# Two transformer layers: three mixing branches, feed-forward and gated per-layer projection

A Trainium2 kernel in Tile, and a series of changes to it. Each change is traced through the code, then its result is given.

Each layer walks the list `UNITS`; every unit takes its weight chunks from `next_chunk`, which keeps up to three chunks loaded ahead through `raw`, `hi` and `lo` slots. Scalar and vector (or gpsimd) split each fp32 chunk into a high and a low part, and `rows` or `token_tiles` sums three products per weight into PSUM tiles of tag `d`. Attention and index work runs as generators in two task queues; `pump` steps them between the matmuls of a unit, paced by the modelled clock `self.T`, and their PSUM tiles use tags `tp` and `qk`. Data dependencies and slot releases are tracked by the scheduler, which may reorder ready instructions but fills the tiles of one tag in code order.

## The inputs

The reference program's inputs, by name, type and shape:

~~~text
x_prompt: float32 [1, 512, 1024]
x_sample: float32 [8, 16, 1024]
cache_b_k: float32 [2, 8, 512, 2, 64]
cache_b_v: float32 [2, 8, 512, 2, 64]
cache_b_kidx: float32 [2, 8, 512, 32]
cache_c_k: float32 [2, 8, 512, 8, 64]
cache_c_v: float32 [2, 8, 512, 8, 64]
p_prompt: float32 [2, 1, 512, 256]
p_sample: float32 [2, 8, 16, 256]
norm_mix: float32 [2, 1024]
w_in: float32 [2, 1024, 6696]
gate_bias: float32 [2, 3072]
a_vnorm: float32 [2, 512]
a_ws: float32 [2, 4, 128, 128]
a_bias: float32 [2, 4, 128]
b_qnorm: float32 [2, 64]
b_knorm: float32 [2, 64]
w_br_a: float32 [2, 512, 1024]
w_br_b: float32 [2, 512, 1024]
w_br_c: float32 [2, 512, 1024]
w_out: float32 [2, 1024, 1024]
norm_ffn: float32 [2, 1024]
w_ffn_in: float32 [2, 1024, 5632]
w_ffn_out: float32 [2, 2816, 1024]
norm_ple: float32 [2, 1024]
w_ple_gate: float32 [2, 1024, 1024]
w_ple_proj: float32 [2, 256, 1024]
~~~

## The kernel

This version passes the check below. Parts that the changes do not touch are left out, as marked.

~~~python
from contextlib import ExitStack
import numpy as np
import concourse.bass as bass
import concourse.bacc as bacc
import concourse.tile as tile
from concourse import mybir
F32 = mybir.dt.float32
F32R = mybir.dt.float32r
BF = mybir.dt.bfloat16
U32 = mybir.dt.uint32
AF = mybir.ActivationFunctionType
OP = mybir.AluOpType
AX = mybir.AxisListType
PSUM = bass.MemoryType.PSUM
L = 2
D = 1024
NP, NS = 512, 128
NT = NP + NS
HN = NT // 2
KD = D // 128
EPS = 1e-6
DFF = 2816
FGROUPS = (8, 8, 6)
PAST = 512
NW = 312
N_IQ, N_IK, N_IW, N_CV, N_BV, N_ALL = 0, 256, 288, 296, 808, 936
NK = PAST + 16
NB = 8
TOPK_P, TOPK_S = 128, 132
NEG = -1e30
INADM = -2e38
TAKEN = -3e38
SIGN = 0x80000000
COL = {}
# ... lines 35 to 39 left out
def _cols(name, first, n):
    return np.arange(COL[name] + first, COL[name] + first + n)
def _bq_cols(j):
    return np.concatenate([_cols("bq", 64 * j, 64), _cols("bq", 64 * (j + 4), 64)])
def _br_b_rows():
    return np.concatenate([np.r_[64 * j:64 * j + 64, 64 * (j + 4):64 * (j + 4) + 64] for j in range(4)])
def _chunk(w, ks, cols):
    return [(w, k, cols) for k in ks]
ORDER = ("cq0 ck0 av0 cq1 av1 ck1 cq2 au0 au1 ck2 cq3 au2 ck3 au3 "
         "bk0 bq0 ga0 ga1 bq1 ga2 bq2 ga3 ga4 bq3 ga5 ga6 ga7")
def layer_units():
    units = []
    def full(name, arg, w, cols):
        units.append((name, arg, [_chunk(w, range(KD), cols)]))
    def av(j):
        c = _cols("av", 256 * j, 256)
        units.append(("av", j, [_chunk("w_in", range(0, 4), c), _chunk("w_in", range(4, 8), c)]))
    def branch(b, c):
        ch = [_chunk("w_in", range(KD), _cols("g" + b, 128 * c, 128))]
        if c % 2 == 0:
            ch.append([("w_br_" + b, k, np.arange(128 * e, 128 * e + 128)) for e in (c, c + 1) for k in range(4)])
        units.append(("merge_" + b, c, ch))
    nb = np.concatenate([_cols("iq", 0, 256), _cols("ik", 0, 32), _cols("iw", 0, 8), _cols("cv", 0, 512), _cols("bv", 0, 128)])
    for j in range(3):
        c = nb[NW * j:NW * j + NW]
        units.append(("nb", j, [_chunk("w_in", r, c) for r in (range(0, 3), range(3, 6), range(6, 8))]))
    for u in ORDER.split():
        name, j = u[:2], int(u[2])
        if name == "av":
            av(j)
        elif name == "ga":
            branch("a", j)
        elif name == "bq":
            full("bq", j, "w_in", _bq_cols(j))
        else:
            full(name, j, "w_in", _cols(name, 128 * j, 128))
    for b in "cb":
        for c in range(KD):
            branch(b, c)
    for c in range(KD):
        full("out", c, "w_out", np.arange(128 * c, 128 * c + 128))
    m0 = 0
    for gi, n in enumerate(FGROUPS):
        for m in range(n):
            lo = 128 * (m0 + m)
            units.append(("ffn", (gi, m), [_chunk("w_ffn_in", range(KD), np.arange(lo, lo + 128)),
                                          _chunk("w_ffn_in", range(KD), np.arange(DFF + lo, DFF + lo + 128))]))
        for c in range(KD):
            units.append(("ffo", (gi, c), [_chunk("w_ffn_out", range(m0, m0 + n), np.arange(128 * c, 128 * c + 128))]))
        m0 += n
    for c in range(KD):
        ch = [_chunk("w_ple_gate", range(KD), np.arange(128 * c, 128 * c + 128))]
        if c % 4 == 0:
            ch.append([("w_ple_proj", k, np.arange(128 * e, 128 * e + 128)) for e in range(c, c + 4) for k in range(2)])
        units.append(("ple", c, ch))
    return units
UNITS = layer_units()
CHUNKS = [ch for u in UNITS for ch in u[2]]
NCH = len(CHUNKS)
CHW = [sum(len(c) for _, _, c in ch) for ch in CHUNKS]
C_ID, C_CM, C_ADM, C_CMS, C_T, C_BO, C_IND, C_PAR, C_N = 0, 128, 256, 384, 400, 416, 418, 426, 442
G_MIX, G_FFN, G_PLE, G_BIAS, G_Q, G_K, G_N = 0, 8, 16, 24, 48, 49, 50
def constants():
# ... lines 103 to 113 left out
    c[:, C_PAR:C_PAR + 8] = np.arange(8) % 2 == 0
    c[:, C_PAR + 8:C_PAR + 16] = np.arange(8) % 2 == 1
    return c
ND, NQ, NTP = 4, 1, 2
LAG, LOAD1, LOAD4, START = 1.2, 3.5, 8.0, 2.5
PAIRED = (("c", 0), ("c", 1), ("c", 2), ("c", 3), ("b", 0), ("b", 1), ("b", 2), ("b", 3), "bs")
LO_POOL = (18, 37)
def body(tc, A):
    nc = tc.nc
    with ExitStack() as ex:
        cst = ex.enter_context(tc.tile_pool(name="cst", bufs=1))
        big = ex.enter_context(tc.tile_pool(name="big", bufs=1))
        wp = ex.enter_context(tc.tile_pool(name="wp", bufs=3))
        wk = ex.enter_context(tc.tile_pool(name="wk", bufs=2))
        sm = ex.enter_context(tc.tile_pool(name="sm", bufs=4))
        ps = ex.enter_context(tc.tile_pool(name="ps", bufs=1, space=PSUM))
        K = Net(tc, A, cst, big, wp, wk, sm, ps)
        for l in range(L):
            K.layer(l)
class Task:
    def __init__(self, kind, gen, due):
        self.kind, self.gen, self.due, self.held, self.past = kind, gen, due, False, False
class Net:
    def __init__(self, tc, A, cst, big, wp, wk, sm, ps):
        nc = tc.nc
        self.tc, self.nc, self.A = tc, nc, A
        self.cst, self.big, self.wp, self.wk, self.sm, self.ps = cst, big, wp, wk, sm, ps
        self.con = con = cst.tile([128, C_N], F32, name="con")
        self.ident = con[:, C_ID:C_ID + 128]
        self.cmask = con[:, C_CM:C_CM + 128]
        self.adm = con[:, C_ADM:C_ADM + 128]
        self.gcol = []
        for l in range(L):
            g = cst.tile([128, G_N], F32, name=f"gcol{l}")
            (nc.gpsimd if l else nc.sync).dma_start(g, A["cols"][l])
            self.gcol.append(g)
        self.ones = cst.tile([128, 1], F32, name="ones")
        nc.vector.memset(self.ones, 1.0)
        self.zero = cst.tile([128, 1], F32, name="zero")
        nc.vector.memset(self.zero, 0.0)
        self.half = cst.tile([128, 16], F32, name="half")
        nc.vector.memset(self.half, -0.5)
        self.T, self.qk_free, self.tp_due = 0.0, 0.0, [0.0, 0.0]
        self.n_loaded = 0
        self.ready = []
        self.later = []
        self.x = big.tile([128, KD, NT], F32, tag="m20", name="x0")
        self.load_chunk(3, lambda k: nc.sync.dma_start(self.x[:, k], A["xT"][:, k]))
        nc.sync.dma_start(con, A["con"])
        for k in range(3, KD):
            if k in (3, 6):
                self.load_chunk()
            nc.sync.dma_start(self.x[:, k], A["xT"][:, k])
    def load_chunk(self, pieces=1, also=None):
        nc, i = self.nc, self.n_loaded
        self.n_loaded += 1
        w = CHW[i % NCH] // pieces
        raw = self.wp.tile([128, 1024], F32, tag="raw", name=f"raw{i}", bufs=2)
        hi = self.wp.tile([128, 1024], F32R, tag="hi", name=f"hi{i}")
        lo = self.wp.tile([128, 1024], F32R, tag="lo", name=f"lo{i}")
        low = nc.gpsimd if LO_POOL[0] <= i % NCH < LO_POOL[1] else nc.vector
        for p in range(pieces):
            c = slice(w * p, w * p + w)
            nc.sync.dma_start(raw[:, c], self.A["w"][i // NCH, i % NCH, :, c])
            if also:
                also(p)
            def split(c=c):
                nc.scalar.activation(hi[:, c], raw[:, c], AF.Copy)
                low.tensor_tensor(lo[:, c], raw[:, c], hi[:, c].bitcast(F32), op=OP.subtract)
            if p:
                self.later.append(split)
            else:
                split()
        self.ready.append((hi, lo))
    def next_chunk(self):
        while len(self.ready) < 3 and self.n_loaded < L * NCH:
            self.load_chunk()
        return self.ready.pop(0)
    def rows(self, ch, first, n, rh, rl, both=False):
        nc = self.nc
        pt = [self.ps.tile([128, 512], F32, tag="d", name="pd", bufs=ND) for _ in range(2)]
        hi, lo = ch
        def one(h, k):
            sl = slice(HN * h, HN * h + HN)
            ws = slice(128 * (first + k), 128 * (first + k) + 128)
            for i, (a, b) in enumerate(((hi, rh), (hi, rl), (lo, rh))):
                self.mm(pt[h][:, :HN], a[:, ws], b[:, k, sl], start=(k == 0 and i == 0), stop=(k == n - 1 and i == 2))
        for u in range(2 * n):
            one(u % 2, u // 2) if both else one(u // n, u % n)
            if u % 2 == 1 and u < 2 * n - 1:
                self.pump()
        return pt
    def token_tiles(self, ch, width, spec, xh, xl):
        nc = self.nc
        for t in range(5):
            pt = self.ps.tile([128, 512], F32, tag="d", name="pn", bufs=ND)
            i = 0
            for (hi, lo), ks in zip(ch, spec):
                for kk, k in enumerate(ks):
                    ws = slice(width * kk, width * kk + width)
                    xt = slice(128 * t, 128 * t + 128)
                    for a, b in ((xh, hi), (xl, hi), (xh, lo)):
                        self.mm(pt[:, :width], a[:, k, xt], b[:, ws], start=(i == 0), stop=(i == 3 * KD - 1))
                        i += 1
                    if i in (9, 18):
# ... lines 219 to 221 left out
    def mm(self, out, a, b, start=True, stop=True):
        n, m = b.free_size(), a.free_size()
        self.T += (0.0075 + 0.00044 * n if a.dtype == F32R else 2 * max(0.112, 0.00084 * n) * (0.5 if m <= 64 else 1))
        self.nc.tensor.matmul(out, a, b, start=start, stop=stop)
    def split(self, hi, lo, src):
        self.nc.scalar.activation(hi, src, AF.Copy)
        self.nc.vector.tensor_tensor(lo, src, hi.bitcast(F32), op=OP.subtract)
    def transpose(self, out, src):
        self.T += 0.11
        self.nc.tensor.transpose(out, src, self.ident)
    def tp(self, name):
        self.tp_due = [self.tp_due[1], self.T + 1.0]
        return self.ps.tile([128, 512], F32, tag="tp", name=name, bufs=NTP)
    def qk2(self, name):
        return self.ps.tile([128, 2, 512], F32, tag="qk", name=name, bufs=NQ)
    def pair(self, pool, tags):
        return [pool.tile([128, KD, NT], F32R, tag=t, name=t, bufs=1) for t in tags]
    def norm(self, x, g0, xh, xl):
        nc, gl = self.nc, self.gl
        acc = self.wk.tile([128, NT], F32, tag="t", name="nacc")
        for k in range(KD):
            if self.later:
                self.later.pop(0)()
            if k == 0:
                sq = acc
            elif k % 2:
                sq = self.wk.tile([128, NT], F32, tag="t2", name="nsq", bufs=1)
            else:
                sq = self.wk.tile([128, NT], F32, tag="t", name="nsq")
            g = gl[:, g0 + k:g0 + k + 1]
            nc.scalar.activation(xh[:, k], x[:, k], AF.Copy, scale=g)
            nc.vector.scalar_tensor_tensor(xl[:, k], x[:, k], g, xh[:, k].bitcast(F32), op0=OP.mult, op1=OP.subtract)
            nc.scalar.activation(sq, x[:, k], AF.Square)
            if k:
                nc.vector.tensor_tensor(acc, acc, sq, op=OP.add)
        cs = self.tp("cs")
        for t in range(5):
            self.mm(cs[:, t:t + 1], acc[:, 128 * t:128 * t + 128], self.ones, start=True, stop=True)
        rsc = self.sm.tile([128, 5], F32, tag="rsc", name="rsc")
        nc.vector.tensor_scalar(rsc, cs[:, :5], 1.0 / D, EPS, op0=OP.mult, op1=OP.add)
        nc.gpsimd.tensor_tensor(rsc, rsc, self.half[:, :5], op=OP.pow)
        self.rsc = rsc
        return xh, xl
    def spread_norm(self):
        nc, rsc = self.nc, self.rsc
        self.rs = rs = self.wk.tile([128, NT], F32, tag="rs", name="rs", bufs=1)
        b0, b1 = self.spread(lambda t: rsc[:, t:t + 1].to_broadcast([128, 128]))
        nc.scalar.activation(rs[:, :512], b0, AF.Copy)
        nc.scalar.activation(rs[:, 512:], b1[:, :128], AF.Copy)
    def spread(self, col):
        b0, b1 = self.tp("sp0"), self.tp("sp1")
        for t in range(5):
            o = b0[:, 128 * t:128 * t + 128] if t < 4 else b1[:, :128]
            self.mm(o, col(t), self.ident, start=True, stop=True)
        return b0, b1
    def scaled(self, pt, dst, n0=0):
        for h in range(2):
            sl = slice(HN * h, HN * h + HN)
            self.nc.vector.tensor_tensor(dst[:, sl], pt[h][:, :HN], self.rs[:, sl], op=OP.mult)
    def prompt_part(self, pt, dst, mul=1.0):
        rs = self.rs
        for p, sl in ((pt[0][:, :HN], slice(0, HN)), (pt[1][:, :NP - HN], slice(HN, NP))):
            self.nc.vector.scalar_tensor_tensor(dst[:, sl], p, mul, rs[:, sl], op0=OP.mult, op1=OP.mult)
    def layer(self, l):
# ... lines 286 to 294 left out
        self.at = phase.enter_context(self.tc.tile_pool(name=f"at{l}", bufs=2))
        for name, arg, chunks in UNITS:
            if name == "out" and arg == 0:
                phase.close()
                phase = ExitStack()
                self.at = phase.enter_context(self.tc.tile_pool(name=f"ff{l}", bufs=2))
# ... lines 301 to 305 left out
    def new_keys(self, wn, tag, heads, values, ot):
# ... lines 307 to 309 left out
        r = self.at.tile([128, 8, NB, 16], F32, tag=tag, name="nkr", bufs=1)
        nc.vector.tensor_tensor(r, p[:, :128].rearrange("p (h t) -> p h t", h=8)[:, :, None, :].to_broadcast([128, 8, NB, 16]),
                                self.con[:, C_IND:C_IND + 8][:, None, :, None].to_broadcast([128, 8, NB, 16]), op=OP.mult)
        yield LAG * 1.7
        av = self.tp("nka")
        for j in range(4):
            for s in range(2):
                self.mm(av[64 * s:64 * s + 64, 128 * j:128 * j + 128], values(j, s),
                                 r[:, heads(j, s)].rearrange("p b t -> p (b t)"), start=True, stop=True)
        nc.vector.tensor_tensor(ot, ot, av.rearrange("p (j n) -> p j n", j=4), op=OP.add)
    def batch_rows(self, b):
        t = self.at.tile([128, 8, 16], BF, tag="es", name="es", bufs=1)
        nc, con = self.nc, self.con
        nc.gpsimd.tensor_scalar(t, con[:, C_T:C_T + 16][:, None, :].to_broadcast([128, 8, 16]),
                                con[:, C_IND + b:C_IND + b + 1], None, op0=OP.mult)
        return t.rearrange("p h t -> p (h t)")
    def pump(self):
        if self.busy:
            return
        self.busy = True
        for q in (self.sc, self.si):
            going = True
            while going:
                going = False
                for i, t in enumerate(q[:2]):
                    if t.due <= self.T and (i == 0 or t.kind == q[0].kind and t.kind in PAIRED and q[0].past and not t.held):
                        self.step(q, t)
                        going = True
                        break
        self.busy = False
    def step(self, q, t):
        self.T = max(self.T, t.due)
        try:
            wait = next(t.gen)
        except StopIteration:
            q.remove(t)
            return
        t.held = isinstance(wait, tuple)
        t.past |= t.held
        t.due = self.T + (wait[0] if t.held else wait)
    def until(self, q, *names):
        while any(t.kind in names for t in q):
            self.step(q, q[0])
    def add(self, q, kind, gen):
        q.append(Task(kind, gen, self.T + START))
    def room(self, n):
        while self.T < sorted(self.tp_due)[n - 1]:
            yield sorted(self.tp_due)[n - 1] - self.T
    def logits_room(self, held):
        while self.T < self.qk_free:
            yield self.qk_free - self.T
        self.qk_free = self.T + held
    def u_nb(self, j, ch):
        nc, S, A, l = self.nc, self.S, self.A, self.l
        if j == 0:
            ib = self.at.tile([128, 5 * NW + 1024], F32, tag="oh", name="ib", bufs=1)
# ... lines 366 to 368 left out
            S["ikr"] = self.at.tile([128, 128], F32, tag="mbs", name="ikr", bufs=1)
            ir = self.at.tile([128, 1536], F32R, tag="ol", name="ir", bufs=1)
            S["kst"] = ir[:, 0:512]
            S["qst"] = ir[:, 512:].rearrange("p (h n) -> p h n", h=8)
            S["v4"] = self.at.tile([128, 640], F32, tag="v4", name="v4", bufs=1)
        v4 = S["v4"]
        c0 = NW * j
        for t, pt in self.token_tiles(ch, NW, (range(0, 3), range(3, 6), range(6, 8)), *self.mh):
            if j == 0:
                o = S["nat"][:, t]
            elif t < 4:
                o = self.wk.tile([128, NW], F32, tag="t2", name="nbt", bufs=1)
# ... lines 381 to 389 left out
    def vpair(self, first, m):
        vt = self.at.tile([128, 4, 128], F32, tag="vp" + m, name="vp", bufs=1)
        self.nc.sync.dma_start(vt, self.A["o_nb"][self.l, 0:4, :, first:first + 128].rearrange("t p n -> p t n"))
        return vt
    def u_av(self, j, ch):
        nc, S, l = self.nc, self.S, self.l
        if j == 0:
            va = self.big.tile([128, 5120], F32, tag="m20", name="va")
            S["v"] = va[:, :2560].rearrange("p (t n) -> p t n", t=5)
            S["au"] = va[:, 2560:].rearrange("p (g n) -> p g n", g=4)
            S["vss"] = self.sm.tile([128, 2, 5], F32, tag="vss", name="vss", bufs=1)
        v, vss = S["v"], S["vss"]
        for t, pt in self.token_tiles(ch, 256, (range(0, 4), range(4, 8)), *self.mh):
            cs = slice(256 * j, 256 * j + 256)
            nc.scalar.activation(v[:, t, cs], pt[:, :256], AF.Gelu_apprx_tanh, scale=self.rsc[:, t:t + 1])
            sq = self.wk.tile([128, 256], F32, tag="t2", name="vsq", bufs=1)
            nc.scalar.activation(sq, v[:, t, cs], AF.Square, accum_out=vss[:, j, t:t + 1])
        if j == 1:
            ws = self.at.tile([128, 2, 4, 128], F32, tag="bqbd", name="ws", bufs=1)
            nc.sync.dma_start(ws.rearrange("p a g n -> p (a g n)"), self.A["gm"][l, :, 0:1024])
            bias = self.at.tile([128, 4, 128], F32, tag="otb", name="gbias", bufs=1)
            nc.sync.dma_start(bias.rearrange("p g n -> p (g n)"), self.A["gm"][l, :, 1024:1536])
            vg = self.wk.tile([128, 512], F32, tag="t2", name="vgain", bufs=1)
            nc.sync.dma_start(vg, self.A["gm"][l, :, 1536:2048])
            S["ws"], S["bias"] = ws, bias
            rv = self.sm.tile([128, 5], F32, tag="rv", name="rv", bufs=1)
# ... lines 416 to 421 left out
    def u_au(self, g, ch):
# ... lines 423 to 433 left out
        t = self.wk.tile([128, NT], F32, tag="t", name="gmt")
# ... lines 435 to 440 left out
    def bdt(self, tag):
        t = self.at.tile([128, 1024], F32, tag=tag, name=tag, bufs=1)
        self.nc.gpsimd.memset(t, 0.0)
        return t
    def u_cq(self, j, ch):
        nc, S, rs = self.nc, self.S, self.rs
        if j == 0:
            S["cqbd"] = self.bdt("cqbd").rearrange("p (j b n) -> p j b n", j=4, b=NB)
            S["cks"] = self.at.tile([128, 4, 128], F32, tag="cks", name="cks", bufs=1)
        pt = self.rows(ch[0], 0, KD, *self.mh, both=(j == 0))
        z = self.wk.tile([128, NT], F32, tag="t", name="cqz")
# ... lines 452 to 460 left out
    def stack_q(self, z):
        nc = self.nc
        q = self.at.tile([128, 2, NP], F32R, tag="qs", name="qs")
        for s in range(2):
            a, b = slice(64 * s, 64 * s + 64), slice(64 - 64 * s, 128 - 64 * s)
            nc.scalar.activation(q[a, s], z[a, :NP], AF.Copy)
            nc.gpsimd.tensor_tensor(q[b, s], z[a, :NP], q[a, s].bitcast(F32), op=OP.subtract)
        return q
    def stack_k(self, z):
        nc = self.nc
        k = self.at.tile([128, 2, NP], F32R, tag="kst", name="ks", bufs=1)
        kl = self.at.tile([128, 2, NP], F32R, tag="klo", name="kl", bufs=1)
        for s in range(2):
            a, b = slice(64 * s, 64 * s + 64), slice(64 - 64 * s, 128 - 64 * s)
            nc.scalar.activation(k[a, s], z[a, :NP], AF.Copy)
            nc.scalar.activation(k[b, s], z[a, :NP], AF.Copy)
            nc.vector.tensor_tensor(kl[a, s], z[a, :NP], k[a, s].bitcast(F32), op=OP.subtract)
            nc.scalar.activation(kl[b, s], kl[a, s].bitcast(F32), AF.Copy)
        return k, kl
    def logits(self, out, q, k, i, s, n):
        ks, kl = k
        n = max(n, 256)
        qs = slice(128 * i, 128 * i + 128)
        self.mm(out[:, :n], q[:, s, qs], ks[:, s, :n], start=True, stop=False)
        self.mm(out[:, :n], q[:, s, qs], kl[:, s, :n], start=False, stop=True)
    def u_ck(self, j, ch):
        nc, S, rs, l = self.nc, self.S, self.rs, self.l
        pt = self.rows(ch[0], 0, KD, *self.mh)
        k = self.wk.tile([128, NT], F32, tag="t", name="ckz")[:, :NP]
# ... lines 490 to 500 left out
    def head_rms(self, sq, dst, div):
        nc = self.nc
        cs = self.tp("hcs")
        for t in range(5):
            self.mm(cs[:, 2 * t:2 * t + 2], sq[:, 128 * t:128 * t + 128], self.con[:, C_BO:C_BO + 2],
                             start=True, stop=True)
        r = self.sm.tile([128, 10], F32, tag="hr", name="hr")
        nc.vector.tensor_scalar(r, cs[:, :10], 1.0 / div, EPS * 64 / div, op0=OP.mult, op1=OP.add)
        nc.gpsimd.tensor_tensor(dst, r.rearrange("p (t s) -> p t s", s=2),
                                self.half[:, :10].rearrange("p (t s) -> p t s", s=2), op=OP.pow)
    def u_bk(self, j, ch):
        nc, S = self.nc, self.S
        pt = self.rows(ch[0], 0, KD, *self.mh)
        z = self.wk.tile([128, NT], F32, tag="t", name="bkz")
        self.scaled(pt, z)
        sq = self.wk.tile([128, NT], F32, tag="t2", name="hsq", bufs=1)
        nc.scalar.activation(sq, z, AF.Square)
        r = self.sm.tile([128, 5, 2], F32, tag="rk", name="rk", bufs=1)
        self.head_rms(sq, r, 64)
        S["bkz"], S["rk"] = z, r
    def key_norm(self):
        nc, S, l, gl = self.nc, self.S, self.l, self.gl
        z, r = S["bkz"], S["rk"]
        rb = self.wk.tile([128, 5, 2, 64], F32, tag="t2", name="hrb", bufs=1)
# ... lines 525 to 527 left out
        ks = self.at.tile([128, NS], F32, tag="bks", name="bks", bufs=1)
# ... lines 529 to 535 left out
    def u_bq(self, j, ch):
        nc, S, rs, gl = self.nc, self.S, self.rs, self.gl
        if j == 0:
            S["bqbd"] = self.bdt("bqbd").rearrange("p (b n) -> p b n", b=NB)
            S["bvp"] = self.vpair(N_BV, "b")
            S["rq"] = self.sm.tile([128, 5, 4, 2], F32, tag="rq", name="rq", bufs=1)
# ... lines 542 to 547 left out
        z = self.wk.tile([128, NT], F32, tag="t", name="bqz")
# ... lines 549 to 556 left out
        sq = self.wk.tile([128, NT], F32, tag="t2", name="hsq", bufs=1)
# ... lines 558 to 564 left out
    def reload(self, br):
        src = []
        for j in range(4):
            if br == "a":
                t = self.S["au"][:, j]
            else:
                tag = ("lb", "lb", "g", "g")[j] if br == "b" else ("g", "g", "cqbd", "cks")[j]
                t = self.at.tile([128, NT], F32, tag=tag, name="ot", bufs=2 if tag in ("lb", "g") else 1)
                self.nc.sync.dma_start(t, self.A["s_o" + br][self.l, :, j])
            src.append(t)
        return src
    def branch_in(self, br, src):
        o = [self.at.tile([128, 4, NT], F32R, tag=t, name=t + br, bufs=1) for t in ("oh", "ol")]
        for j in range(4):
            self.split(o[0][:, j], o[1][:, j], src[j])
        self.S["o"] = o
    def merge(self, br, c, ch):
# ... lines 582 to 587 left out
        g = self.wk.tile([128, NT], F32, tag="t", name="gt")
# ... lines 589 to 591 left out
        if c == 0:
            self.branch_in(br, src)
            if br == "a":
                S["mg"] = self.big.tile([128, KD, NT], F32, tag="m20", name="mg")
# ... lines 596 to 606 left out
    def u_merge_a(self, c, ch):
        self.merge("a", c, ch)
    def u_merge_b(self, c, ch):
        self.merge("b", c, ch)
    def u_merge_c(self, c, ch):
        self.merge("c", c, ch)
    def u_out(self, c, ch):
        S = self.S
        if c == 0:
            mh, ml = self.pair(self.big, ("xh", "xl"))
            for k in range(KD):
                self.split(mh[:, k], ml[:, k], S["mg"][:, k])
            S["m"] = (mh, ml)
            S["x"] = self.big.tile([128, KD, NT], F32, tag="m20", name="x")
            src = self.A["xs"] if self.l else self.A["xT"]
            for k in range(KD):
                self.nc.gpsimd.dma_start(S["x"][:, k], src[:, k])
        self.addx(c, self.rows(ch[0], 0, KD, *S["m"], both=(c == 0)))
    def addx(self, c, pt):
        x = self.S["x"]
        for h in range(2):
            sl = slice(HN * h, HN * h + HN)
            self.nc.vector.tensor_tensor(x[:, c, sl], x[:, c, sl], pt[h][:, :HN], op=OP.add)
    def u_ffn(self, a, ch):
# ... lines 631 to 640 left out
        g = self.wk.tile([128, NT], F32, tag="t", name="fg")
# ... lines 642 to 644 left out
        u = self.wk.tile([128, NT], F32, tag="t2", name="fu", bufs=1)
# ... lines 646 to 648 left out
    def u_ffo(self, a, ch):
        gi, c = a
        self.addx(c, self.rows(ch[0], 0, FGROUPS[gi], *self.S["mid"], both=(c == 0)))
    def u_ple(self, c, ch):
        nc, S, l = self.nc, self.S, self.l
        if c == 0:
            S["fx"] = self.norm(S["x"], G_PLE, *self.pair(self.at, ("fh", "fl")))
            pb = self.at.tile([128, 2, 2, NT], F32R, tag="pb", name="pb", bufs=1)
            for k in range(2):
                pr = self.at.tile([128, NT], F32, tag="lb", name="pr")
# ... lines 659 to 666 left out
        g = self.wk.tile([128, NT], F32, tag="t", name="pg")
# ... lines 668 to 671 left out
        for h in range(2):
# ... lines 673 to 675 left out
            if l == L - 1:
                nc.sync.dma_start(self.A["o_y"][:, c, sl], x[:, c, sl])
    def topk(self, sc, n, k):
        nc = self.nc
        m8 = self.sm.tile([128, 8], F32, tag="m8", name="m8")
        while k > 0:
            nc.vector.max(out=m8, in_=sc[:, :n])
            if k < 8:
                nc.vector.memset(m8[:, k:], TAKEN)
            nc.vector.match_replace(out=sc[:, :n], in_to_replace=m8, in_values=sc[:, :n], imm_value=TAKEN)
            k -= 8
    def index_prompt(self):
        nc, S, wk = self.nc, self.S, self.wk
        nat, kst, qst, iqbd, ikr = S["nat"], S["kst"], S["qst"], S["iqbd"], S["ikr"]
        iw = self.sm.tile([128, 5, 8], F32, tag="iw", name="iw", bufs=1)
        nc.vector.tensor_scalar(iw, nat[:, :, N_IW:N_IW + 8], 1.0 / 16, None, op0=OP.mult)
        kr = self.at.tile([128, 5, 4, 32], F32, tag="lb", name="kr")
        for t in range(5):
            nc.gpsimd.tensor_copy(kr[:, t], nat[:, t, N_IK:N_IK + 32][:, None, :].to_broadcast([128, 4, 32]))
        yield 1.5
        p, p1 = self.tp("ikT"), self.tp("ikT4")
        for t in range(5):
            self.transpose(p[:, 128 * t:128 * t + 128] if t < 4 else p1[:, :128], kr[:, t].rearrange("p r e -> p (r e)"))
        nc.scalar.activation(kst[0:96], p[0:96], AF.Copy)
        nc.scalar.activation(kst[96:128], p[96:128], AF.Copy, scale=0.0)
        nc.vector.tensor_tensor(kst[32:64], p[32:64], kst[32:64].bitcast(F32), op=OP.subtract)
        nc.scalar.activation(ikr, p1[:, :128], AF.Copy)
        yield 1.0
        S["mb"] = {0: self.adm}
        for i in range(1, 4):
            n = 128 * (i + 1)
            qr = self.at.tile([128, 8, 4, 32], F32, tag="lb", name="qr")
            for r in range(4):
                nc.gpsimd.tensor_copy(qr[:, :, r], nat[:, i, 0:256].rearrange("p (h e) -> p h e", h=8))
            yield 2.2
            for hh in range(2):
                p = self.tp("iqT")
                for h in range(4):
                    self.transpose(p[:, 128 * h:128 * h + 128], qr[:, 4 * hh + h].rearrange("p r e -> p (r e)"))
                qs = qst[:, 4 * hh:4 * hh + 4].rearrange("p h n -> p (h n)")
                nc.scalar.activation(qs, p, AF.Copy)
                nc.vector.tensor_tensor(qs[64:96], p[64:96], qs[64:96].bitcast(F32), op=OP.subtract)
            yield LAG * 1.6
            sc = self.at.tile([128, NK], F32, tag="sc", name="sc", bufs=1)
            for hp in range(4):
                yield from self.logits_room(LAG * (0.4 + 1.7e-3 * n))
                qk = self.qk2("ix")
                r = self.at.tile([128, 2, 512], F32, tag="lb", name="ixr")
                for s in range(2):
                    self.mm(qk[:, s, :n], qst[:, 2 * hp + s], kst[:, :n], start=True, stop=True)
                nc.scalar.activation(r[:, :, :n], qk[:, :, :n], AF.Relu)
                for s in range(2):
                    h = 2 * hp + s
                    w = iw[:, i, h:h + 1]
                    if h == 0:
                        nc.vector.tensor_scalar(sc[:, :n], r[:, s, :n], w, 0.0, op0=OP.mult, op1=OP.add)
                    else:
                        nc.vector.scalar_tensor_tensor(sc[:, :n], r[:, s, :n], w, sc[:, :n], op0=OP.mult, op1=OP.add)
                yield LAG * (0.2 + 2.2e-3 * n)
            nc.vector.tensor_scalar(sc[0:64, n - 64:n], sc[0:64, n - 64:n], 0.0, INADM, op0=OP.mult, op1=OP.add)
            for _ in range(0, TOPK_P, 16):
                self.topk(sc, n, 16)
                yield LAG * (0.5 + 4.8e-3 * n)
            mb = self.at.tile([128, n], BF, tag=f"mb{i}", name=f"mb{i}", bufs=1)
            nc.vector.tensor_scalar(mb, sc[:, :n], TAKEN, NEG, op0=OP.not_equal, op1=OP.mult)
            S["mb"][i] = mb
        iws = self.at.tile([128, 2, 128], F32, tag="iws", name="iws", bufs=1)
        ia = self.at.tile([128, 8, 16], F32, tag="osb", name="iwa", bufs=1)
# ... lines 744 to 757 left out
                sl = slice(32 * r, 32 * r + 32)
                nc.vector.tensor_copy(iqbd[sl, j, :, 16 * r:16 * r + 16],
                                      p[sl, 128 * j:128 * j + 128].rearrange("p (b t) -> p b t", b=NB))
        yield LAG * 2.2
    def index_sample(self):
        nc, S, wk, l = self.nc, self.S, self.wk, self.l
        iqbd, ikr, iws = S["iqbd"], S["ikr"], S["iws"]
        sc = self.at.tile([128, NK], F32, tag="sc", name="scs", bufs=1)
        kx = self.past("ka", self.A["kidx"][l, 0])
        yield LOAD1
        for b in range(NB):
            nc.gpsimd.tensor_copy(kx[:, PAST:], ikr[:, 16 * b:16 * b + 16])
            yield 0.4
            yield from self.logits_room(LAG * 0.9)
            qk = self.qk2("ixs")
            for hf in range(2):
                for j in range(2):
                    self.mm(qk[64 * j:64 * j + 64, hf, :264], iqbd[:, j, b], kx[:, 264 * hf:264 * hf + 264],
                                     start=True, stop=True)
            if b < NB - 1:
                kx = self.past("ka" if b % 2 else "kv", self.A["kidx"][l, b + 1])
            loaded = self.T + LOAD1
            r = self.at.tile([128, 2, 264], F32, tag="lb", name="ixsr")
            nc.scalar.activation(r, qk[:, :, :264], AF.Relu)
            pr = slice(32 * (b // 2), 32 * (b // 2) + 32)
            if b % 2 == 0:
                r0 = r
            else:
                yield LAG * 0.9
                for hf in range(2):
                    p = self.tp("is")
                    for k, rr in ((0, r0), (1, r)):
                        self.mm(p[pr, :264], iws[:, k, pr], rr[:, hf], start=(k == 0), stop=(k == 1))
                    nc.scalar.activation(sc[pr, 264 * hf:264 * hf + 264], p[pr, :264], AF.Copy)
            yield max(loaded - self.T, 0.3)
        k = TOPK_S
        while k > 0:
            self.topk(sc, NK, min(k, 16))
            k -= 16
            yield LAG * 3.0
        mbs = self.at.tile([128, NK], BF, tag="mbs", name="mbs", bufs=1)
        nc.vector.tensor_scalar(mbs, sc, TAKEN, NEG, op0=OP.not_equal, op1=OP.mult)
        S["mbs"] = mbs
        yield 0.5
    def past(self, tag, src):
        t = self.at.tile([128, NK], F32, tag=tag, name=tag, bufs=4 if tag == "kc" else 1)
        self.nc.sync.dma_start(t[:, :PAST], src)
        return t
    def turn(self, src, n, m):
        nc = self.nc
        wT = self.at.tile([128, 4, 128], F32, tag="wT" + m, name="wT")
        p = self.tp("tpw")
        for k in range(n):
            self.transpose(p[:, 128 * k:128 * k + 128], src(k))
        nc.scalar.activation(wT[:, :n], p[:, :128 * n].rearrange("p (k n) -> p k n", n=128), AF.Copy)
        return wT
    def av_prompt(self, w, vt, o, j, i, m):
        nc = self.nc
        yield from self.room(2)
        wT = [self.turn(lambda k: w[:, s, 128 * k:128 * k + 128], i + 1, m) for s in range(2)]
        yield 0.8 + 0.1 * i
        yield from self.room(1)
        ot = self.at.tile([128, 128], F32, tag="os" + m, name="ots", bufs=1)
        av = self.tp("av")
        for k in range(i + 1):
            for s in range(2):
                sl = slice(64 * s, 64 * s + 64)
                self.mm(av[sl, :128], vt[:, k, sl], wT[s][:, k], start=(k == 0), stop=(k == i))
        nc.vector.tensor_copy(ot, av[:, :128])
        nc.sync.dma_start(o[:, j, 128 * i:128 * i + 128], ot)
    def suffix_product(self, a, n):
        r = a[:, n - 1::-1]
        self.nc.vector.tensor_tensor_scan(r, r, self.zero.to_broadcast([128, n]), 1.0, op0=OP.mult, op1=OP.add)
    def stick_prompt(self, j, i, q, k, vt):
        nc = self.nc
        n = 128 * (i + 1)
        yield from self.logits_room(LAG * (0.9 + 1.7e-3 * n))
        qk = self.qk2("cz")
        for s in range(2):
            self.logits(qk[:, s], q, k, i, s, n)
        g = self.at.tile([128, 2, 513], F32, tag="g", name="cg")
        nc.vector.tensor_tensor(qk[:, :, n - 128:n], qk[:, :, n - 128:n],
                                self.cmask[:, None, :].to_broadcast([128, 2, 128]), op=OP.add)
        nc.gpsimd.memset(g[:, :, n:n + 1], 1.0)
        nc.scalar.activation(g[:, :, :n], qk[:, :, :n], AF.Sigmoid, scale=-1.0)
        yield LAG * (0.9 + 1.7e-3 * n)
        for s in range(2):
            self.suffix_product(g[:, s], n)
        nc.vector.tensor_tensor(g[:, :, :n], g[:, :, 1:n + 1], g[:, :, :n], op=OP.subtract)
        yield (LAG * (0.6 + 6.6e-3 * n),)
        yield from self.av_prompt(g, vt, self.A["s_oc"][self.l], j, i, "c")
    def stick_sample(self):
        nc, S, l = self.nc, self.S, self.l
        o = self.A["s_oc"][l]
        cqbd, cks, v4 = S["cqbd"], S["cks"], S["v4"]
        kc = [self.past("kc", self.A["c_k"][l, 0, :, j]) for j in range(4)]
        loaded = self.T + LOAD4
        ot = self.at.tile([128, 4, NS], F32, tag="otc", name="otc", bufs=1)
        wn = self.at.tile([128, NS], F32, tag="wnc", name="wn", bufs=1)
        for b in range(NB):
            bs = slice(16 * b, 16 * b + 16)
            yield max(loaded - self.T, 0.3)
            for j in range(4):
                nc.gpsimd.tensor_copy(kc[j][:, PAST:], cks[:, j, bs])
            yield 0.6
            yield from self.logits_room(LAG * 1.2)
            qk = self.qk2("czs")
            for hf in range(2):
                for j in range(4):
                    self.mm(qk[32 * j:32 * j + 32, hf, :264], cqbd[:, j, b], kc[j][:, 264 * hf:264 * hf + 264],
                            start=True, stop=True)
            vc = [self.past("kc", self.A["c_v"][l, b, k]) for k in range(4)]
            loaded = self.T + LOAD4
            g = self.at.tile([128, NK + 1], F32, tag="g", name="cgs")
            nc.vector.tensor_tensor(qk[:, 1, 248:264], qk[:, 1, 248:264], self.con[:, C_CMS:C_CMS + 16], op=OP.add)
            nc.gpsimd.memset(g[:, NK:], 1.0)
            nc.scalar.activation(g[:, :NK].rearrange("p (h n) -> p h n", h=2), qk[:, :, :264], AF.Sigmoid, scale=-1.0)
            yield LAG * 1.2
            self.suffix_product(g, NK)
            nc.vector.tensor_tensor(wn[:, bs], g[:, PAST + 1:], g[:, PAST:NK], op=OP.subtract)
            nc.vector.tensor_tensor(g[:, :PAST], g[:, 1:PAST + 1], g[:, :PAST], op=OP.subtract)
            yield LAG * 2.4
            yield from self.room(1)
            wT = self.turn(lambda k: g[:, 128 * k:128 * k + 128], 4, "c")
            yield max(loaded - self.T, 1.0)
            yield from self.room(1)
            av = self.tp("avs")
            for k in range(4):
                for j in range(4):
                    js = slice(32 * j, 32 * j + 32)
                    self.mm(av[js, :128], wT[:, k, js], vc[k][:, 128 * j:128 * j + 128], start=(k == 0), stop=(k == 3))
            if b < NB - 1:
                kc = [self.past("kc", self.A["c_k"][l, b + 1, :, j]) for j in range(4)]
                loaded = self.T + LOAD4
            at = self.at.tile([128, 128], F32, tag="osc", name="at", bufs=1)
            nc.scalar.activation(at, av[:, :128], AF.Copy)
            yield 0.7
            yield from self.room(1)
            p = self.tp("ot")
            self.transpose(p[:, :128], at)
            pv = p[:, :128].rearrange("p (j s t) -> p s j t", j=4, s=2)
            for s in range(2):
                sl = slice(64 * s, 64 * s + 64)
                nc.vector.tensor_copy(ot[sl, :, bs], pv[sl, s])
        yield 0.5
        yield from self.new_keys(wn, "cqbd", lambda j, s: 2 * j + s,
                                 lambda j, s: v4[:, 128 * j + 64 * s:128 * j + 64 * s + 64], ot)
        nc.sync.dma_start(o[:, :, NP:], ot)
    def dsa_prompt(self, j, i, q):
# ... lines 907 to 911 left out
        lg = self.at.tile([128, 2, 512], F32, tag="lb", name="blg")[:, :, :n]
        st = self.sm.tile([128, 3, 2], F32, tag="st", name="st")
# ... lines 914 to 927 left out
    def dsa_sample(self):
# ... lines 929 to 931 left out
        def keys(b):
            d["k", b] = self.past("ka", self.A["b_k"][l, b]), self.T + LOAD1
        def values(b):
            d["v", b] = self.past("kv", self.A["b_v"][l, b]), self.T + LOAD1
        def first():
            ra = self.at.tile([128, 2, 4, 16], F32, tag="osb", name="ra", bufs=1)
# ... lines 938 to 945 left out
            d["r2"] = self.sm.tile([128, 8], F32, tag="r2", name="r2", bufs=1)
            nc.vector.tensor_copy(d["r2"], p[:, :8])
            d["ot"] = self.at.tile([128, 4, NS], F32, tag="otb", name="otb", bufs=1)
            d["wn"] = self.at.tile([128, NS], F32, tag="iws", name="wn", bufs=1)
        def last():
            yield from self.new_keys(d["wn"], "bqbd", lambda j, s: 4 * s + j, lambda j, s: v4[:, 512 + 64 * s:576 + 64 * s],
                                     d["ot"])
            nc.sync.dma_start(self.A["s_ob"][l][:, :, NP:], d["ot"])
# ... lines 954 to 957 left out
    def dsa_batch(self, b, d, keys, values):
# ... lines 959 to 974 left out
        st = self.sm.tile([128, 3], F32, tag="st", name="sts")
        lg = self.at.tile([128, NK], F32, tag="lb", name="blgs")
# ... lines 977 to 998 left out
def host(inputs):
# ... lines 1000 to 1019 left out
    cols[:, :, G_Q] = np.tile(f["b_qnorm"], (1, 2))
    cols[:, :, G_K] = np.tile(f["b_knorm"], (1, 2))
# ... lines 1022 to 1031 left out
    a["kidx"] = np.tile(f["cache_b_kidx"].transpose(0, 1, 3, 2), (1, 1, 4, 1))
# ... lines 1033 to 1038 left out
OUT_SHAPES = {"o_y": (128, KD, NT), "o_bk": (L, 128, NT), "o_ck": (L, 4, 128, NT), "o_nb": (L, 5, 128, N_ALL),
              "o_av": (L, 128, 512)}
SCRATCH = {"xs": (128, KD, NT), "s_ob": (L, 128, 4, NT), "s_oc": (L, 128, 4, NT)}
# ... lines 1042 to 1047 left out
    def two(a, heads):
        w = a.shape[-1] // heads if heads else a.shape[-1]
        t = (heads, w) if heads else (w,)
        return (a[:, :NP].reshape(L, 1, NP, *t), a[:, NP:].reshape(L, NB, 16, *t))
# ... lines 1052 to 1055 left out
def build(arrays):
    nc = bacc.Bacc("TRN2", target_bir_lowering=False, num_devices=1)
    A = {}
    for n, v in arrays.items():
        A[n] = nc.dram_tensor(n, v.shape, mybir.dt.from_np(v.dtype), kind="ExternalInput").ap()
    for n, s in OUT_SHAPES.items():
        A[n] = nc.dram_tensor(n, s, F32, kind="ExternalOutput").ap()
    for n, s in SCRATCH.items():
        A[n] = nc.dram_tensor(n, s, F32, kind="Internal").ap()
    with tile.TileContext(nc) as tc:
        body(tc, A)
    return nc
def kernel(**inputs):
    from concourse.bass_utils import run_bass_kernel_spmd as _run
    arrays = host(inputs)
    nc = build(arrays)
    r = _run(nc, [arrays], core_ids=[0])
    return unpack(r.results[0])
~~~

## The check

Each version is built for the chip and then run in the instruction-level simulator with its race detector on. The run must end, and the outputs must be finite and agree with the reference within bounds. A version can fail by a data race (a PSUM bank conflict among them), a semaphore race, a deadlock, NaN or inf, wrong values, a read of memory that it has not written, or a refusal by the build. The simulator fills memory that was never written with NaN and refuses most reads of bytes that still belong to an earlier tile. Tile gives a tile its slot at its first write; tiles of one tag take their slots in the order in which the code first writes them, while other ready work may be reordered; a deadlock over slots is found when the kernel is built.

## Change 1, to the kernel above

~~~diff
--- before.py
+++ after.py
@@ -222,13 +222,13 @@
     def mm(self, out, a, b, start=True, stop=True):
         n, m = b.free_size(), a.free_size()
         self.T += (0.0075 + 0.00044 * n if a.dtype == F32R else 2 * max(0.112, 0.00084 * n) * (0.5 if m <= 64 else 1))
-        self.nc.tensor.matmul(out, a, b, start=start, stop=stop)
+        self.tc.keep_in_program_order(self.nc.tensor.matmul(out, a, b, start=start, stop=stop))
     def split(self, hi, lo, src):
         self.nc.scalar.activation(hi, src, AF.Copy)
         self.nc.vector.tensor_tensor(lo, src, hi.bitcast(F32), op=OP.subtract)
     def transpose(self, out, src):
         self.T += 0.11
-        self.nc.tensor.transpose(out, src, self.ident)
+        self.tc.keep_in_program_order(self.nc.tensor.transpose(out, src, self.ident))
     def tp(self, name):
         self.tp_due = [self.tp_due[1], self.T + 1.0]
         return self.ps.tile([128, 512], F32, tag="tp", name=name, bufs=NTP)
~~~

The change passes every matmul issued by `mm` and every transpose issued by `transpose` to `keep_in_program_order`. Two things are to be checked: whether each `tp`, `qk` or `d` slot that a tensor instruction waits for is released without a tensor instruction later in the code, and whether every operand it reads, `hi` and `lo` included, can be produced without one.

`tp` has two slots, `qk` one and `d` four. `turn` copies `p` into `wT` directly after its transposes, `av_prompt` copies `av` into `ot` directly after its matmuls, and each printed `qk` tile is read by a Relu or a Sigmoid before its task yields again. `rows` fills two `d` tiles, which code such as `addx` or `scaled` empties after it; the printed tasks that `pump` steps inside `rows` take only `tp` and `qk`. So the reader that frees a slot stands above the fill that takes that slot, and it is a scalar or vector instruction, which stays free to be reordered. No tensor instruction further down is needed.

For operands, the split of chunk 3 stands above the matmuls of `("nb", 0)` and waits for a `hi` slot that those matmuls free. Chunk 3 is first read in `("nb", 1)`, behind them in tensor order, and the emptying of `pn` tiles may pass the waiting split. `g` has two slots, and a second paired task stops once it is `held`, so a third `g` is filled below the first one's transposes. Each of these waits points upward in tensor order.

Verdict: it passes the check.

Result: the version passed the check.

## Change 2, to the kernel above

~~~diff
--- before.py
+++ after.py
@@ -153,7 +153,7 @@
         nc.vector.memset(self.zero, 0.0)
         self.half = cst.tile([128, 16], F32, name="half")
         nc.vector.memset(self.half, -0.5)
-        self.T, self.qk_free, self.tp_due = 0.0, 0.0, [0.0, 0.0]
+        self.T, self.qk_free, self.tp_due, self.todo = 0.0, 0.0, [0.0, 0.0], []
         self.n_loaded = 0
         self.ready = []
         self.later = []
@@ -178,8 +178,9 @@
             if also:
                 also(p)
             def split(c=c):
-                nc.scalar.activation(hi[:, c], raw[:, c], AF.Copy)
-                low.tensor_tensor(lo[:, c], raw[:, c], hi[:, c].bitcast(F32), op=OP.subtract)
+                with self.tc.high_priority(offset=200):
+                    nc.scalar.activation(hi[:, c], raw[:, c], AF.Copy)
+                    low.tensor_tensor(lo[:, c], raw[:, c], hi[:, c].bitcast(F32), op=OP.subtract)
             if p:
                 self.later.append(split)
             else:
~~~

The change issues both instructions of each weight split under `high_priority(offset=200)` and adds an unused list `todo`. Two things are to be checked: whether a split moved ahead of earlier instructions can get its `hi` and `lo` slots without holding up the work that releases them, and whether each split still follows the DMA that fills its part of `raw`.

`hi` and `lo` have three slots each. When the first `nb` unit runs, chunks 0, 1 and 2 hold them, and the split of chunk 3 stands above the unit's matmuls. It needs a slot that is freed by matmuls at `t` = 4. Those matmuls, and the instructions that empty their `d` tiles, read nothing of chunk 3, so no dependency leads from the releasing work back to the split. `high_priority(offset=200)` changes the choice among ready instructions; a split without a slot is not ready, and scalar and vector go on with the other work. First writes of tag `hi` keep code order, so chunk 4 cannot take the slot due to chunk 3.

Each DMA writes `raw[:, c]`; `split(c=c)` binds the same columns, and its activation reads them, so it depends on that DMA at any priority. The subtract reads `hi[:, c]` and depends on the activation. Chunk 0's three pieces of 312 columns each carry their own dependency, including the two deferred in `later`. A `raw` slot is reused only after all of its readers. No printed line reads `todo`.

Verdict: it passes the check.

Result: the version passed the check.

## Change 3, to the kernel above

~~~diff
--- before.py
+++ after.py
@@ -844,7 +844,7 @@
         for s in range(2):
             self.suffix_product(g[:, s], n)
         nc.vector.tensor_tensor(g[:, :, :n], g[:, :, 1:n + 1], g[:, :, :n], op=OP.subtract)
-        yield (LAG * (0.6 + 6.6e-3 * n),)
+        yield (LAG * (1.6 + 6.6e-3 * n),)
         yield from self.av_prompt(g, vt, self.A["s_oc"][self.l], j, i, "c")
     def stick_sample(self):
         nc, S, l = self.nc, self.S, self.l
@@ -860,7 +860,7 @@
             for j in range(4):
                 nc.gpsimd.tensor_copy(kc[j][:, PAST:], cks[:, j, bs])
             yield 0.6
-            yield from self.logits_room(LAG * 1.2)
+            yield from self.logits_room(LAG * 2.0)
             qk = self.qk2("czs")
             for hf in range(2):
                 for j in range(4):
~~~

The change lengthens the held wait before `av_prompt` in `stick_prompt` and the `qk` reservation that `stick_sample` passes to `logits_room`. Two things are to be checked: whether the two `g` slots and the `wTc` and `osc` tiles can still be handed on in the resulting task order, and whether every task waiting on `qk_free` still advances under `pump` and `until`.

`pump` looks at `q[:2]`. The second task may step only if it has the head's kind, `q[0].past` is set and `not t.held`. A `stick_prompt` task fills one `g` and then yields a tuple, which sets `held` and `past`. As second task it then stops until the head, which still has its own `g` to read in `av_prompt`, is removed. So two `g` tiles are live at most, for any length of that wait. `av_prompt` follows the held yield, so among these tasks only the head runs it: it fills its two `wTc` tiles, reads both, and writes `ots` in `osc`, which the DMA to `s_oc` frees. `stick_sample` yields plain numbers, never sets `past`, and as head admits no partner.

`logits_room` loops while `self.T < self.qk_free` and yields the difference. `step` sets `self.T = max(self.T, t.due)`, and `until` steps the head whether or not it is due, so each such yield carries `self.T` up to `qk_free`. The reservation of `LAG * 2.0`, 2.4 in place of 1.44, is added once per `czs` tile. The numbers delay tasks and remove none.

Verdict: it passes the check.

Result: the version passed the check.

## Change 4, to the kernel above

~~~diff
--- before.py
+++ after.py
@@ -133,9 +133,21 @@
 class Task:
     def __init__(self, kind, gen, due):
         self.kind, self.gen, self.due, self.held, self.past = kind, gen, due, False, False
+class Ordered:
+    def __init__(self, tc, engine):
+        self.tc, self.engine = tc, engine
+    def __getattr__(self, op):
+        f = getattr(self.engine, op)
+        def call(*args, **kw):
+            return self.tc.keep_in_program_order(f(*args, **kw))
+        return call
+class Engines:
+    def __init__(self, tc):
+        self.tensor, self.vector, self.scalar = (Ordered(tc, e) for e in (tc.nc.tensor, tc.nc.vector, tc.nc.scalar))
+        self.gpsimd, self.sync = tc.nc.gpsimd, tc.nc.sync
 class Net:
     def __init__(self, tc, A, cst, big, wp, wk, sm, ps):
-        nc = tc.nc
+        nc = Engines(tc)
         self.tc, self.nc, self.A = tc, nc, A
         self.cst, self.big, self.wp, self.wk, self.sm, self.ps = cst, big, wp, wk, sm, ps
         self.con = con = cst.tile([128, C_N], F32, name="con")
~~~

The change wraps the tensor, vector and scalar engines in `Ordered`, so that all their instructions pass through `keep_in_program_order`, while gpsimd and sync stay as they were. Two things are to be checked: whether the `hi` write in `load_chunk` can get its slot without scalar or vector instructions ordered after it, and whether the same holds for `stack_q` and `stack_k` writing `qs` and `kst`.

`__init__` loads and starts splitting chunks 0, 1 and 2, which fills the three slots of `hi`. The unit `("nb", 0)` takes three chunks, and its second and third `next_chunk` calls find `self.ready` below three and run `load_chunk()` for chunks 3 and 4. So the scalar write of chunk 3's `hi`, and the vector subtract that reads it (3 is below `LO_POOL[0]` = 18), stand above the unit's first matmul.

That write needs the slot of chunk 0, 1 or 2, and `token_tiles` reads all three again for each `t`, up to `t` = 4. The fifth `pn` finds `ND` = 4 slots of `d` taken. By the Trainium skill's page on PSUM, gpsimd and DMA cannot reach PSUM, so scalar or vector must empty the first `pn`. In program order scalar stands behind the `hi` write and vector behind the subtract that needs it. The `hi` write waits for the `t` = 4 matmuls, these for a `d` slot, the slot for that emptying, and the emptying for the `hi` write.

`stack_q` and `stack_k` first write `qs` and `kst` through the same ordered scalar engine, after the `nb` units that open `UNITS`; the circle closes before them.

Verdict: it deadlocks.

Result: the version deadlocked.

~~~text
DeadlockException: Deadlock detected!
Tile cg_1097 (needed by I-1099, InstMemset from kernel.py::853) is waiting for a slot of tag 'g' of pool 'at0' (bufs=2); all of that tag's slots are held by cg_1002, cg_1038.
Tile es_4967 (needed by I-4968, InstTensorScalarPtr from kernel.py::335) is waiting for a slot of tag 'es' (without tag= or offset=, a tile's tag is its name) of pool 'at0' (bufs=1); all of that tag's slots are held by es_4896.
Tile bqbd_2828 (needed by I-2829, InstMemset from kernel.py::455) is waiting for a slot of tag 'bqbd' (without tag= or offset=, a tile's tag is its name) of pool 'at0' (bufs=1); all of that tag's slots are held by ws_1546.
Tile raw5_334 (needed by I-337, InstDMACopy from kernel.py::189) is waiting for a slot of tag 'raw' of pool 'wp' (bufs=2); all of that tag's slots are held by raw3_171, raw4_177.
[cut]
~~~

## Change 5, on top of change 1

~~~diff
--- before.py
+++ after.py
@@ -222,7 +222,7 @@
     def mm(self, out, a, b, start=True, stop=True):
         n, m = b.free_size(), a.free_size()
         self.T += (0.0075 + 0.00044 * n if a.dtype == F32R else 2 * max(0.112, 0.00084 * n) * (0.5 if m <= 64 else 1))
-        self.tc.keep_in_program_order(self.nc.tensor.matmul(out, a, b, start=start, stop=stop))
+        self.nc.tensor.matmul(out, a, b, start=start, stop=stop)
     def split(self, hi, lo, src):
         self.nc.scalar.activation(hi, src, AF.Copy)
         self.nc.vector.tensor_tensor(lo, src, hi.bitcast(F32), op=OP.subtract)
~~~

The change removes `keep_in_program_order` from the matmuls in `mm` and leaves it on the transposes in `transpose`. Two things are to be checked: whether the `tp` slots shared by ordered transposes and reorderable matmuls are always released without a transpose held behind the one waiting, and whether matmuls accumulating into one `d`, `qk` or `tp` tile still run from `start` to `stop` in order.

`tp` has two slots and its tiles are first written in code order, by transposes in `turn` and `index_prompt`, by matmuls in `spread`, `head_rms` and `av_prompt`. Each of these is emptied in the same step by scalar or vector: `turn` into `wT`, `av_prompt` into `ot`, `spread_norm` into `rs`. An `av` tile needs `wT`, whose transposes stand above it, then the copy into `ot`, whose slot is freed by a DMA. The sample path copies `avs` into `at` before `at` is transposed. So in the printed code the release of a slot asks only for transposes above the waiting one, and holding transposes in order closes no circle.

Accumulating matmuls write one range: in `rows` all 3n products of half `h` go to `pt[h][:, :HN]`, in `logits` both go to `out[:, :n]`, in `av_prompt` all `k` go to `av[sl, :128]`. Each is a write after a write on the same bytes of one tile, so the tracked dependency keeps code order from `start` to `stop` without the call. Reads of the tile follow the last write. The two `s` halves of `av` start at partitions 0 and 64, separate quadrants, so one `start` does not clear the other's bits.

Verdict: it passes the check.

Result: the version passed the check.
